# A change to a kernel

A Trainium2 kernel in raw Bass. Each change is traced through the code before it is run; then its result is given, and at the end why.

## The inputs

From the reference program:

~~~python
D_MODEL = 1024
BATCH = 1
SEQ = 128
DEPTH = 2
DEC_BATCH = 1
DEC_SEQ = 128
PAST_LEN = 128
GRID_W = 64
N_MIXERS = 2
N_ATTN_LAYERS = (DEPTH + N_MIXERS - 1) // N_MIXERS
N_CONV_LAYERS = DEPTH // N_MIXERS
N_HEADS = 8
HEAD_DIM = 64
V_DIM = 2 * HEAD_DIM
ROPE_THETA = 10000.0
Q_BLOCK = 128
CONV_WIDTH = 31
N_EXPERTS = 16
N_GROUPS = 4
EXPERTS_PER_GROUP = N_EXPERTS // N_GROUPS
TOP_K = 2
D_EXPERT = 512
EPS = 1e-6
kernel_name = 'hybrid_diffattn_conformer_moe_prefix_dit_step'
_drawn_inputs = setup_inputs
def setup_inputs(seed: int = 0) -> dict:
    key = jax.random.key(seed)
    ks = list(jax.random.split(key, 40))
    def nrm(i, shape, scale):
        return jax.random.normal(ks[i], shape, jnp.float32) * scale
    D = D_MODEL
    return {
        'x_prompt': nrm(0, (BATCH, SEQ, D), 1.0),
        'x_sample': nrm(1, (DEC_BATCH, DEC_SEQ, D), 1.0),
        'cache_k': nrm(2, (DEC_BATCH, N_ATTN_LAYERS, PAST_LEN, N_HEADS, 2 * HEAD_DIM), 1.0),
        'cache_v': nrm(3, (DEC_BATCH, N_ATTN_LAYERS, PAST_LEN, N_HEADS, V_DIM), 1.0),
        'c': nrm(4, (DEC_BATCH, D), 1.0),
        'c_ctx': nrm(5, (D,), 1.0),
        'norm1_g': 1.0 + nrm(6, (DEPTH, D), 0.02),
        'norm2_g': 1.0 + nrm(7, (DEPTH, D), 0.02),
        'ada_w': nrm(8, (DEPTH, D, 6 * D), 0.5 * D ** -0.5),
        'ada_b': nrm(9, (DEPTH, 6 * D), 0.01),
        'attn_w_qkv': nrm(10, (N_ATTN_LAYERS, D, 3 * D), D ** -0.5),
        'attn_w_o': nrm(11, (N_ATTN_LAYERS, D, D), D ** -0.5),
        'attn_lambda_q1': nrm(12, (N_ATTN_LAYERS, HEAD_DIM), 0.1),
        'attn_lambda_k1': nrm(13, (N_ATTN_LAYERS, HEAD_DIM), 0.1),
        'attn_lambda_q2': nrm(14, (N_ATTN_LAYERS, HEAD_DIM), 0.1),
        'attn_lambda_k2': nrm(15, (N_ATTN_LAYERS, HEAD_DIM), 0.1),
        'attn_subln_g': 1.0 + nrm(16, (N_ATTN_LAYERS, V_DIM), 0.02),
        'conv_w_pw1': nrm(17, (N_CONV_LAYERS, D, 2 * D), D ** -0.5),
        'conv_b_pw1': nrm(18, (N_CONV_LAYERS, 2 * D), 0.01),
        'conv_w_dw': nrm(19, (N_CONV_LAYERS, CONV_WIDTH, D), CONV_WIDTH ** -0.5),
        'conv_b_dw': nrm(20, (N_CONV_LAYERS, D), 0.01),
        'conv_ln_g': 1.0 + nrm(21, (N_CONV_LAYERS, D), 0.02),
        'conv_ln_b': nrm(22, (N_CONV_LAYERS, D), 0.01),
        'conv_w_pw2': nrm(23, (N_CONV_LAYERS, D, D), D ** -0.5),
        'conv_b_pw2': nrm(24, (N_CONV_LAYERS, D), 0.01),
        'router_w': nrm(25, (D, N_EXPERTS), D ** -0.5),
        'router_bias': nrm(26, (N_EXPERTS,), 0.01),
        'moe_w_gate': nrm(27, (DEPTH, N_EXPERTS, D, D_EXPERT), D ** -0.5),
        'moe_w_up': nrm(28, (DEPTH, N_EXPERTS, D, D_EXPERT), D ** -0.5),
        'moe_w_down': nrm(29, (DEPTH, N_EXPERTS, D_EXPERT, D), D_EXPERT ** -0.5),
        'final_norm_g': 1.0 + nrm(30, (D,), 0.02),
    }
def setup_inputs(seed=0):
    import zlib
    import numpy as np
    out = dict(_drawn_inputs(seed))
    spreads = {}
    factors = {'norm1_g': 2.8,
     'attn_lambda_q2': 8.396,
     'attn_subln_g': 3.379,
     'conv_b_pw1': 18.183,
     'conv_b_dw': 11.588,
     'conv_ln_g': 10.573,
     'conv_ln_b': 30.456,
     'conv_b_pw2': 8.0,
     'final_norm_g': 7.506,
     'cache_k': 8.0,
     'cache_v': 8.0}
    for name, (base, spread) in spreads.items():
        noise = np.random.default_rng([zlib.crc32(name.encode()), seed]).standard_normal(out[name].shape)
        drawn = base * np.exp(spread * noise) if base else spread * noise
        out[name] = jnp.asarray(drawn.astype(out[name].dtype))
    for name, factor in factors.items():
        out[name] = (out[name] * factor).astype(out[name].dtype)
    return out
~~~

## The kernel

This version passes the check below. Parts that the changes do not touch are left out, as marked.

~~~python
from contextlib import ExitStack
import numpy as np
import concourse.bass as bass
from concourse import mybir
F32 = mybir.dt.float32
F32R = mybir.dt.float32r
I32 = mybir.dt.int32
ALU = mybir.AluOpType
ACT = mybir.ActivationFunctionType
AX = mybir.AxisListType.X
P = 128
D = 1024
DC = D // P
T = 128
HT = T // 2
NH = 8
# ... lines 17 to 20 left out
FC = FE // P
# ... lines 22 to 60 left out
def constants():
# ... lines 62 to 72 left out
    cols = np.tile(np.arange(grid_w, dtype=np.float32), T // grid_w)
    n_freq = HD // 4
    inv = (np.float32(10000.0) ** (-np.arange(n_freq, dtype=np.float32) / np.float32(n_freq))).astype(np.float32)
    ang = np.stack([rows[:, None] * inv, cols[:, None] * inv], axis=1).astype(np.float32)
# ... lines 77 to 99 left out
def blocks_ahead(e):
    for step, what in ((e, "D1"), (e, "U0"), (e, "U1"), (e + 1, "G0"), (e + 1, "G1"), (e + 1, "D0")):
        exists = (e > 0 or step > 0) and what != NATIVE and step <= NE and (step > 0 if what[0] == "D" else step < NE)
        yield expert_place(step, what) if exists else None
def trunk_kernel(nc, a, y_prompt, y_sample, new_k, new_v):
    ctx = ExitStack()
    with ctx:
        base = 16512
        place = [base]
        def at(name, off, shape, dt=F32):
            return nc.alloc_sbuf_tensor_at(name, shape, dt, offset=off)
# ... lines 111 to 118 left out
        split_at = take(6 * 8192)
        w_hi = at("w_hi", split_at, [P, HI, 4, 512], F32R)
        x = sb("x", [P, 2, D])
        h_at = take(8192)
        h = at("h", h_at, [P, 2, D])
        hT_lo = at("hT_lo", h_at, [P, DC, 2, T], F32R)
        mod_at = take(6 * 4096)
        mod = at("mod", mod_at, [P, 6, D])
        hT_at = take(8192)
        hT = at("hT", hT_at, [P, DC, 2, T])
        hT_hi = at("hT_hi", hT_at, [P, DC, 2, T], F32R)
        hTm = at("hTm", hT_at, [P, DC, 2, P])
# ... lines 131 to 136 stand in the diff
        yl = at("yl", mod_at + 4096, [P, 2, 512], F32R)
        g_lo = at("g_lo", mod_at + 8192, [SLOTS, FE])
        g_sum = at("g_sum", mod_at + 10240, [SLOTS, FE])
        g_silu = at("g_silu", mod_at + 12288, [SLOTS, FE])
        u_lo = at("u_lo", mod_at + 14336, [SLOTS, FE])
        u_sum = at("u_sum", mod_at + 16384, [SLOTS, FE])
# ... lines 143 to 147 left out
        cache_v_sb = at("cache_v_sb", moe_at, [P, D])
        qkv = at("qkv", split_at, [P, 2, 3 * D])
        qT = at("qT", split_at + 24576, [P, NH, 2, T])
        kT = at("kT", split_at + 32768, [P, NH, 2, T])
        cache_k_sb = at("cache_k_sb", split_at + 40960, [P, D])
        ckT = at("ckT", split_at + 45056, [P, NH, T])
        probs = at("probs", split_at, [P, 2, 512])
# ... lines 155 to 161 stand in the diff
        conv_act = at("conv_act", split_at + 26496, [P, DC, 2, 2, HT])
        mean = at("mean", split_at + 34688, [P, 2 * T])
        rstd_c = at("rstd_c", split_at + 35712, [P, 2 * T])
        sig = at("sig", split_at + 36736, [P, 2, 2 * T])
        wdw_rows = at("wdw_rows", split_at + 38784, [KW, D])
        over_w = at("over_w", split_at, [P, 6, 4, 512])
        over_p = at("over_p", moe_at, [P, 2, SLOTS])
        over_pT = at("over_pT", moe_at + 512, [SLOTS, 2, P])
        over_x = at("over_x", hT_at, [P, DC, SLOTS])
        over_aT = at("over_aT", hT_at + 2048, [P, FC, SLOTS])
        over_y = at("over_y", mod_at, [SLOTS, D])
        over_t = at("over_t", mod_at + 4096, [P, 2, D])
# ... lines 174 to 185 left out
        stat = sb("stat", [P, 72])
# ... lines 187 to 196 left out
        bank = [ctx.enter_context(nc.psum_tensor(f"bank{i}", [P, 512], F32)) for i in range(8)]
        ACC, G, U, DN, X = bank[0:4], bank[4], bank[5], bank[6], bank[7]
        def sem(name):
            return ctx.enter_context(nc.semaphore(name))
# ... lines 201 to 204 left out
        in_first, in_x, in_vec = sem("in_first"), sem("in_x"), sem("in_vec")
        in_cache_k, in_cache_v, in_wdw = sem("in_cache_k"), sem("in_cache_v"), sem("in_wdw")
        out_kv, out_y = sem("out_kv"), sem("out_y")
        act_chain, dve_chain = sem("act_chain"), sem("dve_chain")
        cond_silu, condT_ready = sem("cond_silu"), sem("condT_ready")
# ... lines 210 to 216 stand in the diff
        hT_low = sem("hT_low")
        hT_mm, hT_act, hT_dve = sem("hT_mm"), sem("hT_act"), sem("hT_dve")
        x_mix, x_add, x_moe = sem("x_mix"), sem("x_add"), sem("x_moe")
        qkv_c, qkv_l, roped = sem("qkv_c"), sem("qkv_l"), sem("roped")
        qk_mm, qkT_act, qkT_dve = sem("qk_mm"), sem("qkT_act"), sem("qkT_dve")
        scores_mm, max_done, exp_done = sem("scores_mm"), sem("max_done"), sem("exp_done")
        combined, pT_mm, pT_evac = sem("combined"), sem("pT_mm"), sem("pT_evac")
        pv_mm, o_evac, o_normed, oT_mm, oT_evac = (sem("pv_mm"), sem("o_evac"), sem("o_normed"),
# ... lines 225 to 245 left out
        def high(sc, n, i=None):
# ... lines 247 to 250 left out
            sc.activation(w_hi[:, HI_SLOT[n], :, :], ring[:, n % RING, :, :], ACT.Copy).then_inc(hi_done, 1)
        def low(ve, n, i=None):
# ... lines 253 to 258 left out
        def ada_block(layer, n):
            src = a["ada_w"][layer].rearrange("(p c) n -> p c n", c=DC)
            g, hf = n // 2, n % 2
            return src[:, 4 * hf:4 * hf + 4, g * 512:(g + 1) * 512]
        def qkv_block(n):
            src = a["attn_w_qkv"][0].rearrange("(p c) n -> p c n", c=DC)
            g, hf = n // 2, n % 2
            return src[:, 4 * hf:4 * hf + 4, g * 512:(g + 1) * 512]
        def wo_block(n):
            src = a["attn_w_o"][0].rearrange("(c p) n -> p c n", p=P)
            g, hf = n // 2, n % 2
            return src[:, 4 * hf:4 * hf + 4, g * 512:(g + 1) * 512]
        PW1_ORDER = [0, 2, 1, 3]
        def pw1_block(n):
            src = a["conv_w_pw1"][0].rearrange("(p c) n -> p c n", c=DC)
            g, hf = PW1_ORDER[n // 2], n % 2
            return src[:, 4 * hf:4 * hf + 4, g * 512:(g + 1) * 512]
        def pw2_block(n):
            src = a["conv_w_pw2"][0].rearrange("(c p) n -> p c n", p=P)
            g, hf = n // 2, n % 2
            return src[:, 4 * hf:4 * hf + 4, g * 512:(g + 1) * 512]
        def expert_block(layer, e, what):
            half = int(what[1])
            if what[0] == "D":
                src = a["moe_w_down"][layer, e].rearrange("(p c) n -> p c n", c=FC)
                return src[:, :, 512 * half:512 * half + 512]
            src = a["moe_w_gate" if what[0] == "G" else "moe_w_up"][layer, e].rearrange("(p c) f -> p c f", c=DC)
            return src[:, 4 * half:4 * half + 4, :]
# ... lines 287 to 291 left out
        def evac_transposed(copy, ni, t, q):
            src = bank[2 * t + q][:, :]
            if ni % 2:
                return copy(hTm[:, 4 * q:4 * q + 4, t, :], src.rearrange("p (c i) -> p c i", c=4))
            return copy(transposed(hT if ni else hT_hi, q, t), src.rearrange("p (c g i) -> p c g i", c=4, g=2))
# ... lines 297 to 306 left out
        FIRST = [
# ... lines 308 to 314 left out
        SMALL = [
# ... lines 316 to 327 left out
        X_ROWS = [(x[HT * g:HT * g + HT, t, :], mixed((xp, xl)[g], t, g)) for t in range(2) for g in range(2)]
        IN_FIRST, IN_VEC = 16 * len(FIRST), 16 * len(SMALL)
        @block.sync
        def _(sp):
            def load(n, src, i=None):
                sp.dma_start(ring[:, n % RING, :, :], src).then_inc(landed[n % RING], 16)
            def free(n, i=None):
                if n >= 0:
                    sp.wait_ge(pe_used, lin(i, RING, n + 1))
            def moe_stream(layer):
                def expert_step(e0, i=None):
                    e = lin(i, 2, e0)
                    for what in ("G0", "G1", "D0", "D1", "U0", "U1"):
                        if (what[0] == "D" and e0 == 0) or (what[0] != "D" and e0 == NE):
# ... lines 342 to 344 left out
                        load(n, expert_block(layer, e - 1 if what[0] == "D" else e, what))
                expert_step(0)
                expert_step(1)
                with sp.Fori(0, 6) as i:
# ... lines 349 to 352 left out
            def overflow(layer):
                sp.wait_ge(routed, 3 * layer + 3)
                n_over = sp.value_load(flag[0:1, 0:1], min_val=0, max_val=1)
                with sp.If(n_over > 0):
                    o = over[layer]
                    for r in range(OVER):
                        with sp.Fori(0, NE) as e:
                            sp.wait_ge(o["dve"], e * OV_DVE + (r * NE * OV_DVE + 1))
                            for j, what in enumerate(("G0", "G1", "U0", "U1", "D0", "D1")):
                                sp.dma_start(over_w[:, j, :, :], expert_block(layer, e, what)).then_inc(o["w"], 16)
            for dst, src in COND:
                sp.dma_start(dst, src).then_inc(in_cond, 16)
            for layer, proj, n_proj, out, n_out in ((0, qkv_block, QKV_BLOCKS, wo_block, WO_BLOCKS),
                                                    (1, pw1_block, PW1_BLOCKS, pw2_block, PW2_BLOCKS)):
# ... lines 367 to 372 stand in the diff
                for n in range(ADA_BLOCKS):
                    free(BASE_ADA2[layer] + n - RING)
                    load(BASE_ADA2[layer] + n, ada_block(layer, ADA_BLOCKS + n))
                for n in range(n_out):
                    free(BASE_OUT[layer] + n - RING)
                    load(BASE_OUT[layer] + n, out(n))
                moe_stream(layer)
                overflow(layer)
            sp.wait_ge(h_ready, 10)
            for t in range(2):
                sp.dma_start(mixed(y_prompt[0], t, 0), h[0:HT, t, :]).then_inc(out_y, 16)
                sp.dma_start(mixed(y_sample[0], t, 1), h[HT:P, t, :]).then_inc(out_y, 16)
            sp.wait_ge(out_y, 64)
            sp.wait_ge(out_kv, 32)
        @block.tensor
        def _(pe):
            def row_bcast(out, r, stop):
                return pe.matmul(out, ident[0:R_ALL, r:r + 1].broadcast_to([R_ALL, P]), rows[:, :],
                                 start=True, stop=stop)
            def adaln(layer):
# ... lines 393 to 407 left out
                def fold(n):
# ... lines 409 to 411 left out
                    if n == 0 and layer == 0:
                        pe.wait_ge(in_first, IN_FIRST)
# ... lines 414 to 416 left out
                    if n in (2, 3):
                        row_bcast(bank[4 + n][:, :], R_G1[layer] + n - 2, True).then_inc(ada_gmm, 1)
# ... lines 419 to 423 left out
            def ada2_chunk(layer, c):
# ... lines 425 to 427 left out
                if k == 0:
                    if n == 0:
                        pe.wait_ge(condM_ready, layer + 1)
                    if n >= len(ADA2_BANKS[layer]):
                        pe.wait_ge(ada2_evac, 6 * layer + n - len(ADA2_BANKS[layer]) + 1)
# ... lines 433 to 439 left out
            def ada2_weights(layer):
                pe.wait_ge(ada2_evac, 6 * layer + 6)
                for q in range(2):
                    row_bcast(bank[2 + q][:, :], R_G2[layer] + q, True).then_inc(ada_gmm, 1)
# ... lines 444 to 474 left out
            def qk_transposes():
                pe.wait_ge(qkv_c, 6)
                pe.wait_ge(in_cache_k, 16)
                for m, (what, g, q) in enumerate(QK_ITEMS):
# ... lines 479 to 482 left out
                    for k in range(4):
                        hd = 4 * q + k
                        src = (cache_k_sb[:, hd * P:(hd + 1) * P] if what == 2
                               else qkv[:, g, what * D + hd * P:what * D + (hd + 1) * P])
                        mm = pe.transpose(bank[m % 4][:, k * P:(k + 1) * P], src, ident)
# ... lines 488 to 513 left out
            def pv(un):
                hd, g = un // 2, un % 2
                pe.wait_ge(pT_evac, un + 1)
                if un:
                    pe.wait_ge(o_evac, un)
                for kc in range(g + 1):
                    val = (cache_v_sb[:, hd * P:(hd + 1) * P] if kc < g
                           else qkv[:, g, 2 * D + hd * P:2 * D + (hd + 1) * P])
# ... lines 522 to 524 left out
            def attention():
                qkv_proj()
                qk_transposes()
                for un in range(2 * NH + 2):
                    if un < 2 * NH:
                        scores(un)
                    for k in range(3 * (un % 3), min(3 * (un % 3) + 3, DC)):
                        ada2_chunk(0, DC * (un // 3) + k)
                    if 1 <= un <= 2 * NH:
# ... lines 534 to 543 stand in the diff
                            mm = pe.transpose(bank[2 * g + q][:, k * P:(k + 1) * P],
# ... lines 545 to 551 stand in the diff
                        wait_block(pe, b)
                        for k in range(4):
                            for t in range(2):
                                c = 4 * hf + k
                                mm = pe.matmul(bank[4 + 2 * n + t][:, :], oT[:, c, t, :],
                                               ring[:, b % RING, k, :], start=(c == 0), stop=(c == DC - 1))
                        mm.then_inc(pe_used, 1)
            def convolution():
# ... lines 560 to 572 left out
                        for c in range(DC):
                            mm = pe.matmul(bank[2 * n + k // 2][:, (k % 2) * 256:(k % 2) * 256 + 256],
                                           ring[:, (b + c // 4) % RING, c % 4, k * P:(k + 1) * P],
                                           hT[:, c, :, :], start=(c == 0), stop=(c == DC - 1))
                            if k == 3 and c % 4 == 3:
                                mm.then_inc(pe_used, 1)
# ... lines 579 to 584 stand in the diff
                mm.then_inc(sum_mm, 1)
                pe.wait_ge(squared, 1)
                for c in range(DC):
# ... lines 588 to 594 stand in the diff
                        row_bcast(bank[4 + 2 * n + t][:, :], R_PW2 + n, False)
                    for hf in range(2):
                        b = BASE_OUT[1] + 2 * n + hf
                        wait_block(pe, b)
                        for k in range(4):
                            for t in range(2):
# ... lines 601 to 618 left out
            def experts(layer):
# ... lines 620 to 655 left out
                def down(e0, hf, i=None):
# ... lines 657 to 660 left out
                    split_product(DN[:, :], lambda c: actT[:, c, :], expert_place(e0, f"D{hf}"), i, 0, True, True)
# ... lines 662 to 712 left out
            def overflow(layer):
                o = over[layer]
                n_over = pe.value_load(flag[0:1, 0:1], min_val=0, max_val=1)
                with pe.If(n_over > 0):
                    for r in range(OVER):
                        with pe.Fori(0, NE) as e:
# ... lines 719 to 747 left out
                                                   start=(c == 0), stop=(c == FC - 1))
                            mm.then_inc(o["pe"], 1)
                            dve_at(10)
                            for t in range(2):
                                for hf in range(2):
# ... lines 753 to 759 stand in the diff
                pe.wait_ge(ada_gcopy, 2 * layer + 2)
                if layer == 0:
                    pe.wait_ge(in_vec, IN_VEC)
                    pe.transpose(X[:, 0:V_ALL], chan_rows[:, :], ident[0:V_ALL, 0:V_ALL]).then_inc(chan_mm, 1)
                transpose_h(2 * layer)
# ... lines 765 to 779 left out
        def _(sc):
            def square_sums(ni):
                for t in range(2):
                    sc.activation(h[:, t, :], x[:, t, :], ACT.Square,
                                  accum_out=stat[:, t:t + 1]).then_inc(ssq, 1)
                sc.wait_ge(ms_ready, ni + 1)
                sc.activation(stat[:, 4:6], stat[:, 2:4], ACT.Sqrt).then_inc(rms_ready, 1)
            def evac_hT(ni):
                for q in range(2):
                    sc.wait_ge(hT_mm, 4 * ni + q + 1)
                    evac_transposed(lambda o, i_: sc.activation(o, i_, ACT.Copy), ni, 0, q).then_inc(hT_act, 1)
            def adaln(layer):
                if layer:
                    sc.wait_ge(x_moe, layer)
                def part(n):
# ... lines 795 to 797 left out
                    sc.activation(ada_part[:, n % 2, :], bank[n % 2][:, :], ACT.Copy).then_inc(part_evac, 1)
                def weights(n):
                    if n in (2, 3):
                        sc.wait_ge(ada_gmm, 4 * layer + n - 1)
                        sc.activation(mod[:, 1, (n - 2) * 512:(n - 1) * 512], bank[4 + n][:, :],
                                      ACT.Copy).then_inc(ada_gcopy, 1)
                for n in range(8):
# ... lines 805 to 811 left out
                    if n == 4:
                        if layer == 0:
                            sc.wait_ge(in_x, 64)
# ... lines 815 to 818 left out
            def first_experts_high(layer):
                if layer == 0:
                    sc.wait_ge(out_kv, 32)
                for what in ("G0", "G1", "U0"):
                    high(sc, BASE_MOE[layer] + expert_place(0, what))
            def ada2_cond(layer):
# ... lines 825 to 830 stand in the diff
                              ada2_bank(layer, n)[:, :], ACT.Copy).then_inc(ada2_evac, 1)
            def attention():
                for n in range(7):
                    if 1 <= n < 6:
                        high(sc, BASE_PROJ[0] + 2 * n)
                        high(sc, BASE_PROJ[0] + 2 * n + 1)
# ... lines 837 to 840 left out
                    sc.activation(qkv[:, 0, n * 512:(n + 1) * 512], bank[4 + 2 * (n % 2)][:, :],
                                  ACT.Copy).then_inc(qkv_c, 1)
                sc.wait_ge(qkv_c, 6)
                ada2_cond(0)
                sc.dma_start(new_k, qkv[:, 0, D:2 * D]).then_inc(out_kv, 16)
                sc.dma_start(new_v, qkv[:, 0, 2 * D:3 * D]).then_inc(out_kv, 16)
                for m in range(0, len(QK_ITEMS), 2):
# ... lines 848 to 850 left out
                    sc.activation(qk_target(m), bank[m % 4][:, :], ACT.Copy).then_inc(qkT_act, 1)
                for un in range(2 * NH + 2):
                    if un and un % 3 == 0:
                        ada2_copy(0, un // 3 - 1)
                    if un < 2 * NH:
# ... lines 856 to 862 left out
                        for m in range(2):
                            sc.activation(probs[:, un % 2, m * 256:m * 256 + w],
                                          bank[4 + 2 * (un % 2) + m][:, 0:w], ACT.Exp,
                                          bias=stat[:, 8 + 2 * (un % 2) + m:9 + 2 * (un % 2) + m],
                                          scale=HD ** -0.5,
                                          accum_out=stat[:, 12 + 2 * (un % 2) + m:13 + 2 * (un % 2) + m])\
                              .then_inc(exp_done, 1)
                    if 1 <= un <= 2 * NH:
                        v = un - 1
                        w = (v % 2 + 1) * P
                        sc.wait_ge(pT_mm, v + 1)
                        if v >= 2:
                            sc.wait_ge(pv_mm, v - 1)
                        sc.activation(probsT[:, v % 2, 0:v % 2 + 1, :], bank[v % 2][:, 0:w],
                                      ACT.Copy).then_inc(pT_evac, 1)
                    if un >= 2:
# ... lines 879 to 888 stand in the diff
                    sc.activation(oT[:, 4 * q:4 * q + 4, :, g * HT:(g + 1) * HT],
                                  bank[m][:, :].rearrange("p (c t i) -> p c t i", c=4, t=2),
                                  ACT.Copy, scale=chan[:, V_SUB:V_SUB + 1]).then_inc(oT_evac, 1)
                first_experts_high(0)
            def convolution():
                for cc in range(DC):
                    q, k = cc // 4, cc % 4
                    sc.wait_ge(pe_used, BASE_PROJ[1] + 4 * q + 4)
                    if cc >= 2:
                        sc.wait_ge(u_done, cc - 1)
                    sc.activation(sig[:, cc % 2, :], bank[4 * q + 2 + k // 2][:, (k % 2) * 256:(k % 2) * 256 + 256],
                                  ACT.Sigmoid, bias=chan[:, V_BPW1 + DC + cc:V_BPW1 + DC + cc + 1])\
                      .then_inc(sig_done, 1)
# ... lines 902 to 907 stand in the diff
                sc.activation(rstd_c[:, :], mean[:, :], ACT.Sqrt).then_inc(std_ready, 1)
                sc.wait_ge(scaled, 1)
                for c in range(DC):
                    sc.activation(conv_act[:, c, :, :, :].rearrange("p t g i -> p g t i"),
                                  conv[:, c, :, :].rearrange("p g (t i) -> p g t i", t=2),
                                  ACT.Silu, bias=chan[:, V_LNB + c:V_LNB + c + 1],
# ... lines 914 to 916 left out
            def experts(layer):
                eo, b0 = NE * layer, BASE_MOE[layer]
                def high_tokens(e0, i=None):
# ... lines 920 to 923 left out
                    sc.activation(xs[:, par, :, 0:SLOTS], X[:, :].rearrange("p (c s) -> p c s", c=DC),
                                  ACT.Copy).then_inc(xs_hi, 1)
                def expert_step(e0, i=None):
# ... lines 927 to 931 left out
                    if e0:
# ... lines 933 to 935 left out
                        sc.activation(u_lo[:, :], U[SLOTS:P, :], ACT.Copy).then_inc(u_low, 1)
                    split()
                    if e0 < NE:
# ... lines 939 to 941 left out
                        sc.activation(g_lo[:, :], G[SLOTS:P, :], ACT.Copy).then_inc(g_low, 1)
                    if e0:
# ... lines 944 to 946 left out
                        sc.activation(actT[:, :, 0:SLOTS], X[:, :].rearrange("p (c s) -> p c s", c=FC)[:, :, 0:SLOTS],
                                      ACT.Copy).then_inc(as_hi, 1)
# ... lines 949 to 963 left out
                    if e0 < NE:
# ... lines 965 to 969 left out
                        sc.activation(selT[:, e0 % 2, :, :], X[:, 0:2 * P], ACT.Copy).then_inc(sel_evac, 1)
                        sc.activation(gate_slot[:, :], X[:, 2 * P:2 * P + 1], ACT.Copy).then_inc(sel_evac, 1)
                    split()
                def high_result(e0, hf, i=None):
                    sc.wait_ge(pe_used, lin(i, RING, b0 + expert_place(e0, f"D{hf}") + 1))
                    if eo + e0 >= 2:
                        sc.wait_ge(scat, lin(i, 4, 2 * (eo + e0 - 2) + hf + 1))
                    sc.activation(yh[:, hf, :], DN[:, :], ACT.Copy).then_inc(yh_done, 1)
# ... lines 978 to 1012 left out
                sc.activation(rs[:, 0, :], G[:, 0:2 * NE], ACT.Sigmoid).then_inc(scores_ready, 1)
                sc.wait_ge(routed, 3 * layer + 3)
                experts(layer)
                overflow(layer)
            sc.wait_ge(x_moe, 2)
# ... lines 1018 to 1024 stand in the diff
            pool.dma_start(cache_v_sb[:, :], a["cache_v"][0, 0].rearrange("t h e -> t (h e)")).then_inc(in_cache_v, 16)
            pool.wait_ge(pe_used, BASE_PROJ[1])
            for lo in (0, PAD + T):
                pool.memset(u_pad[:, :, :, lo:lo + PAD], 0.0).then_inc(pads_zero, 1)
        @block.vector
        def _(ve):
            chain = [0]
            def link(ins):
                chain[0] += 1
                ins.then_inc(dve_chain, 1)
                ve.wait_ge(dve_chain, chain[0])
            def adaln(layer):
# ... lines 1037 to 1040 left out
                for g in range(2):
                    c32 = silu_c[:, g, :].unsqueeze(2).broadcast_to([P, DC, 32])
# ... lines 1043 to 1046 left out
                def finish(n):
                    ve.wait_ge(ada_mm, 6 * layer + n + 1)
                    dst = mod[:, n // 2, (n % 2) * 512:(n % 2) * 512 + 512]
                    src = bank[2 + n % 4][:, :]
                    if n in (2, 3):
                        ve.wait_ge(ada_gcopy, 2 * layer + n - 1)
                        ins = ve.scalar_tensor_tensor(out=dst, in0=src, scalar=1.0, in1=dst,
                                                      op0=ALU.add, op1=ALU.mult)
                    else:
                        ins = ve.tensor_copy(dst, src)
# ... lines 1057 to 1065 left out
                    if n == 5:
                        norm_rows(2 * layer)
                if layer == 0:
                    low(ve, BASE_PROJ[0])
                    low(ve, BASE_PROJ[0] + 1)
            def first_experts_low(layer):
# ... lines 1072 to 1083 stand in the diff
                ve.wait_ge(rms_ready, ni + 1)
                link(ve.reciprocal(stat[:, 6:8], stat[:, 4:6]))
# ... lines 1086 to 1092 stand in the diff
                    link(ve.scalar_tensor_tensor(out=h[:, t, :], in0=x[:, t, :], scalar=stat[:, 6 + t:7 + t],
                                                 in1=mod[:, 3 * w + 1, :], op0=ALU.mult, op1=ALU.mult))
                    ve.tensor_tensor(h[:, t, :], h[:, t, :], mod[:, 3 * w, :], ALU.add).then_inc(h_ready, 1)
            def evac_hT(ni):
                for q in range(2):
                    ve.wait_ge(hT_mm, 4 * ni + 2 + q + 1)
                    evac_transposed(ve.tensor_copy, ni, 1, q).then_inc(hT_dve, 1)
            def add_gated(layer, gate):
                for n in range(2):
                    ve.wait_ge(pe_used, BASE_MOE[layer] - 2 + 2 * n)
                    for t in range(2):
                        cols = slice(n * 512, (n + 1) * 512)
                        link(ve.tensor_tensor(h[:, t, cols], bank[4 + 2 * n + t][:, :], mod[:, gate, cols], ALU.mult))
                        ve.tensor_tensor(x[:, t, cols], x[:, t, cols], h[:, t, cols], ALU.add).then_inc(x_mix, 1)
                ve.wait_ge(x_mix, 4 * layer + 4)
            def vectors():
                ve.wait_ge(in_vec, IN_VEC)
                for k in range(2):
                    link(ve.tensor_tensor(lam_in[:, 2 * k, :], lam_in[:, 2 * k, :], lam_in[:, 2 * k + 1, :], ALU.mult))
                    ve.reduce_sum(lam[:, k:k + 1], lam_in[:, 2 * k, :], AX).then_inc(lam_sums, 1)
                ve.wait_ge(lam_exp, 1)
                link(ve.scalar_tensor_tensor(out=lam[:, 4:5], in0=lam[:, 2:3], scalar=LAMBDA_INIT, in1=lam[:, 3:4],
                                             op0=ALU.add, op1=ALU.subtract))
                ve.wait_ge(chan_mm, 1)
                ve.tensor_copy(chan[:, 0:V_SUB], X[:, 0:V_SUB]).then_inc(chan_ready, 1)
                ve.tensor_scalar(chan[:, V_SUB:V_ALL], X[:, V_SUB:V_ALL], 1.0 - LAMBDA_INIT, None, ALU.mult)\
                  .then_inc(chan_ready, 1)
            def attention():
# ... lines 1121 to 1138 left out
                qk = qkv[:, 1, 0:2 * D].rearrange("p (n a two f) -> p n a two f", n=32, a=2, two=2)
                x1, x2 = qk[:, :, :, 0, :], qk[:, :, :, 1, :]
                cos, sin = (cst[:, c0:c0 + 32].rearrange("p (a f) -> p a f", a=2).unsqueeze(1)
                            .broadcast_to([P, 32, 2, 16]) for c0 in (C_COS, C_SIN))
                s1, s2 = rope_tmp[:, 0], rope_tmp[:, 1]
                ve.tensor_tensor(s1, x1, sin, ALU.mult)
                link(ve.tensor_tensor(s2, x2, sin, ALU.mult))
                ve.tensor_tensor(x1, x1, cos, ALU.mult)
                link(ve.tensor_tensor(x2, x2, cos, ALU.mult))
                ve.tensor_tensor(x1, x1, s2, ALU.subtract)
                ve.tensor_tensor(x2, x2, s1, ALU.add).then_inc(roped, 1)
# ... lines 1150 to 1155 left out
                for un in range(2 * NH + 1):
                    if un < 2 * NH:
# ... lines 1158 to 1160 left out
                        for m in range(2):
                            ins = ve.reduce_max(stat[:, 48 + 2 * b + m:49 + 2 * b + m],
                                                bank[4 + 2 * b + m][:, 0:w], AX)
                        link(ins)
                        ve.tensor_scalar(stat[:, 8 + 2 * b:10 + 2 * b], stat[:, 48 + 2 * b:50 + 2 * b],
                                         -HD ** -0.5, None, ALU.mult).then_inc(max_done, 1)
                    if un:
# ... lines 1168 to 1171 left out
                        link(ve.reciprocal(stat[:, 52 + 2 * b:54 + 2 * b], stat[:, 12 + 2 * b:14 + 2 * b]))
                        link(ve.tensor_tensor(stat[:, 53 + 2 * b:54 + 2 * b], stat[:, 53 + 2 * b:54 + 2 * b],
                                              lam[:, 4:5], ALU.mult))
                        link(ve.tensor_scalar(probs[:, b, 256:256 + w], probs[:, b, 256:256 + w],
                                              stat[:, 53 + 2 * b:54 + 2 * b], None, ALU.mult))
                        ve.scalar_tensor_tensor(out=probs[:, b, 0:w], in0=probs[:, b, 0:w],
                                                scalar=stat[:, 52 + 2 * b:53 + 2 * b],
# ... lines 1179 to 1192 stand in the diff
                for k in range(KW):
                    for ci in range(4):
                        c = 4 * q + ci
                        if k:
                            ve.wait_ge(conv_dve, 4 * (KW * q + k - 1) + ci + 1)
                        shifted = u_pad[:, c, :, k:k + T]
                        if k == 0:
                            ins = ve.tensor_scalar(conv[:, c, :, :], shifted, wdw[:, c, 0:1],
                                                   chan[:, V_BDW + c:V_BDW + c + 1], ALU.mult, ALU.add)
                        else:
                            ins = ve.scalar_tensor_tensor(out=conv[:, c, :, :], in0=shifted,
                                                          scalar=wdw[:, c, k:k + 1], in1=conv[:, c, :, :],
                                                          op0=ALU.mult, op1=ALU.add)
                        ins.then_inc(conv_dve, 1)
            def convolution():
# ... lines 1208 to 1211 left out
                for cc in range(DC):
                    q, k = cc // 4, cc % 4
                    ve.wait_ge(sig_done, cc + 1)
                    ve.scalar_tensor_tensor(out=u_pad[:, cc, :, PAD:PAD + T],
# ... lines 1216 to 1219 left out
                                            op0=ALU.add, op1=ALU.mult).then_inc(u_done, 1)
# ... lines 1221 to 1224 left out
                link(ve.tensor_scalar(mean[:, :], bank[0][:, 0:256], 1.0 / D, None, ALU.mult))
                all_c = conv[:, :, :, :].rearrange("p c g i -> p c (g i)")
                ve.tensor_tensor(all_c, all_c, mean[:, :].unsqueeze(1).broadcast_to([P, DC, 2 * T]),
# ... lines 1228 to 1230 left out
                ve.tensor_scalar(mean[:, :], bank[1][:, 0:256], 1.0 / D, EPS, ALU.mult, ALU.add)\
                  .then_inc(var_ready, 1)
                ve.wait_ge(std_ready, 1)
                link(ve.reciprocal(rstd_c[:, :], rstd_c[:, :]))
                ve.tensor_tensor(all_c, all_c, rstd_c[:, :].unsqueeze(1).broadcast_to([P, DC, 2 * T]),
                                 ALU.mult).then_inc(scaled, 1)
                ada2_scale(1)
                first_experts_low(1)
            def first_max(out, v, n, prio, scratch, top):
                shape = [P, 2, n]
                link(ve.tensor_reduce(top, v, AX, ALU.max))
                link(ve.tensor_tensor(scratch, v, top.unsqueeze(2).broadcast_to(shape), ALU.is_equal))
                link(ve.tensor_tensor(scratch, scratch, prio.unsqueeze(1).broadcast_to(shape), ALU.mult))
                link(ve.tensor_reduce(top, scratch, AX, ALU.max))
                link(ve.tensor_tensor(out, scratch, top.unsqueeze(2).broadcast_to(shape), ALU.is_equal))
            def routing(layer):
# ... lines 1247 to 1252 left out
                link(ve.tensor_tensor(sel, score, bias_b[:, :].unsqueeze(1).broadcast_to([P, 2, NE]), ALU.add))
                s = rs[:, 1, :].rearrange("p (g k) -> p g k", k=4)
                pair = rs[:, 2:4, :].rearrange("p a b -> p (a b)")[:, 0:48].rearrange("p (g k) -> p g k", k=6)
                ve.tensor_tensor(pair[:, :, 0:2], s[:, :, 0:4:2], s[:, :, 1:4:2], ALU.add)
                ve.tensor_tensor(pair[:, :, 2:4], s[:, :, 0:2], s[:, :, 2:4], ALU.add)
                ve.tensor_tensor(pair[:, :, 4:5], s[:, :, 0:1], s[:, :, 3:4], ALU.add)
                link(ve.tensor_tensor(pair[:, :, 5:6], s[:, :, 1:2], s[:, :, 2:3], ALU.add))
                link(ve.tensor_reduce(rs[:, 4, 0:8], pair, AX, ALU.max))
                best = row(6, NG)
                first_max(best, row(4, NG), NG, prio4, row(5, NG), rs[:, 7, 0:2])
                link(ve.tensor_scalar(best, best, BIG, -BIG, ALU.mult, ALU.add))
                v4 = rs[:, 8, :].rearrange("p (g k) -> p g k", k=4)
                link(ve.tensor_tensor(v4, s, rs[:, 6, 0:8].unsqueeze(2).broadcast_to([P, 8, 4]), ALU.add))
                v, one, two = row(8), row(9), row(10)
                first_max(one, v, NE, prio16, row(5), rs[:, 7, 0:2])
                link(ve.scalar_tensor_tensor(out=v, in0=one, scalar=-2.0 * BIG, in1=v, op0=ALU.mult, op1=ALU.add))
                first_max(two, v, NE, prio16, row(5), rs[:, 7, 0:2])
                ve.tensor_tensor(asg[:, :, :], one, two, ALU.add).then_inc(assigned, 1)
                ve.wait_ge(assigned, layer + 1)
                link(ve.tensor_tensor(row(11), score, asg[:, :, :], ALU.mult))
                link(ve.reduce_sum(rs[:, 7, 0:2], row(11), AX))
                link(ve.reciprocal(rs[:, 7, 2:4], rs[:, 7, 0:2]))
                ve.tensor_tensor(gates[:, :, :], row(11), rs[:, 7, 2:4].unsqueeze(2).broadcast_to([P, 2, NE]),
                                 ALU.mult).then_inc(routed, 1)
                link(ve.tensor_scalar(row(9), asg[:, :, :], -FAR, FAR, ALU.mult, ALU.add))
                ve.wait_ge(pos_mm, layer + 1)
                ve.tensor_tensor(pos[:, :, :], row(9), U[:, 0:2 * NE].rearrange("p (t e) -> p t e", t=2),
                                 ALU.add).then_inc(routed, 1)
                link(ve.reduce_max(rs[:, 7, 4:5], U[:, 2 * NE:3 * NE], AX))
                link(ve.tensor_scalar(rs[:, 7, 5:6], rs[:, 7, 4:5], CAP + 0.5, None, ALU.is_gt))
                ve.tensor_copy(flag[:, 0:1], rs[:, 7, 5:6]).then_inc(routed, 1)
                ve.wait_ge(routed, 3 * layer + 3)
            def experts(layer):
# ... lines 1286 to 1304 left out
                def expert_step(e0, i=None):
# ... lines 1306 to 1310 left out
                    if e0:
# ... lines 1312 to 1314 left out
                        ve.tensor_tensor(u_sum[:, :], U[0:SLOTS, :], u_lo[:, :], ALU.add).then_inc(u_folded, 1)
# ... lines 1316 to 1320 left out
                        ve.scalar_tensor_tensor(out=act[0:SLOTS, :], in0=g_silu[:, :], scalar=gate_slot[0:SLOTS, :],
                                                in1=u_sum[:, :], op0=ALU.mult, op1=ALU.mult).then_inc(act_done, 1)
# ... lines 1323 to 1325 left out
                    if e0 < NE:
# ... lines 1327 to 1329 left out
                        ve.tensor_tensor(g_sum[:, :], G[0:SLOTS, :], g_lo[:, :], ALU.add).then_inc(g_folded, 1)
# ... lines 1331 to 1357 left out
                for t in range(2):
                    for hf in range(2):
                        cols = slice(hf * 512, (hf + 1) * 512)
                        link(ve.tensor_tensor(moe_tmp[:, 2 * t + hf, :], ACC[2 * t + hf][:, :], mod[:, 5, cols],
                                              ALU.mult))
                        ve.tensor_tensor(x[:, t, cols], x[:, t, cols], moe_tmp[:, 2 * t + hf, :],
                                         ALU.add).then_inc(x_add, 1)
                ve.wait_ge(x_add, 4 * layer + 4)
            def overflow(layer):
                o = over[layer]
                n_over = ve.value_load(flag[0:1, 0:1], min_val=0, max_val=1)
                with ve.If(n_over > 0):
                    ve.memset(over_g[SLOTS:P, 1, :], 0.0).then_inc(o["dve"], 1)
                    for r in range(OVER):
                        with ve.Fori(0, NE) as e:
# ... lines 1373 to 1379 left out
                            for t in range(2):
                                sig_step(ve.tensor_scalar(over_p[:, t, :], cst[:, C_OVER:C_OVER + SLOTS],
                                                          float(r * SLOTS), pos[:, t, bass.ds(e, 1)],
                                                          ALU.add, ALU.is_equal))
# ... lines 1384 to 1392 left out
                            sig_step(ve.scalar_tensor_tensor(out=over_g[0:SLOTS, 1, :],
                                                             in0=over_g[0:SLOTS, 0, :],
                                                             scalar=gate_slot[0:SLOTS, :], in1=U[0:SLOTS, :],
                                                             op0=ALU.mult, op1=ALU.mult))
# ... lines 1397 to 1403 left out
                            for t in range(2):
                                for hf in range(2):
                                    cols = slice(hf * 512, (hf + 1) * 512)
                                    sig_step(ve.tensor_tensor(over_t[:, t, cols], ACC[2 * t + hf][:, :],
                                                              mod[:, 5, cols], ALU.mult))
                            for t in range(2):
                                for hf in range(2):
                                    cols = slice(hf * 512, (hf + 1) * 512)
                                    sig_step(ve.tensor_tensor(x[:, t, cols], x[:, t, cols],
                                                              over_t[:, t, cols], ALU.add))
# ... lines 1414 to 1431 left out
            for t in range(2):
                for q in range(2):
                    cols = slice(q * 512, (q + 1) * 512)
                    ins = ve.scalar_tensor_tensor(out=h[:, t, cols], in0=x[:, t, cols],
                                                  scalar=stat[:, 6 + t:7 + t], in1=bank[4 + q][:, :],
                                                  op0=ALU.mult, op1=ALU.mult)
# ... lines 1438 to 1443 left out
def kernel(**inputs):
# ... lines 1445 to 1454 left out
    shapes = [(1, T, D), (1, T, D), (1, 1, T, NH, 2 * HD), (1, 1, T, NH, 2 * HD)]
# ... lines 1456 to 1460 left out
~~~

## The check

Each version is built for the chip and then run in the instruction-level simulator with its race detector on. The run must end, and the outputs must be finite and agree with the reference within bounds. A version can fail by a data race, a semaphore race, a deadlock, NaN or inf, wrong values, a read of memory that it has not written, or a refusal by the build. The simulator fills memory that was never written with NaN and refuses most reads of bytes that still belong to an earlier tile. The race detector takes semaphore waits and drains, with what follows from them, as order. Queue order serves between TensorE's matmuls and transposes, except in the row-tile case below; on another engine it does not order a compute instruction's write after an earlier compute instruction's read, whatever the distance. It also counts as data races, when nothing orders them, two engines on one PSUM bank and 32-partition quadrant, reads included; two matmuls from different row tiles of one tiling mode into one bank and quadrant; and two Pool instructions in which different Q7 cores both read or both write the same 16 partitions, the cores being counted from each operand's start partition. A wait on an engine's compute instruction covers its earlier compute instructions. Most reads of SBUF or PSUM bytes last written under another tensor's name are refused, padding included.

## Change 1, to the kernel above

~~~diff
--- before.py
+++ after.py
@@ -131,6 +131,7 @@
         moe_tmp = at("moe_tmp", hT_at, [P, 4, 512])
         condT = at("condT", hT_at, [P, DC, 4, 32], F32R)
         condM = at("condM", hT_at, [P, DC, 2, HT])
+        g2 = at("g2", hT_at + 4096, [P, D])
         ada_part = at("ada_part", hT_at + 4096, [P, 2, 512])
         xs = at("xs", hT_at, [P, 2, DC, P], F32R)
         yh = at("yh", mod_at, [P, 2, 512], F32R)
@@ -155,7 +156,7 @@
         probsT = at("probsT", split_at + 12288, [P, 2, 2, P])
         rope_tmp = at("rope_tmp", split_at + 24576, [P, 2, 32, 2, 16])
         oT = at("oT", split_at + 24576, [P, NH, 2, P])
-        o_sq = at("o_sq", split_at + 32768, [P, 2, D])
+        o_sq = at("o_sq", split_at + 14336, [P, 2, P])
         u_pad = at("u_pad", split_at, [P, DC, 2, T + 2 * PAD])
         conv = at("conv", split_at + 10112, [P, DC, 2, T])
         conv_sq = at("conv_sq", split_at + 18304, [P, DC, 2, T])
@@ -210,7 +211,7 @@
         ada_mm, part_evac, ada_evac = sem("ada_mm"), sem("part_evac"), sem("ada_evac")
         ada_gmm, ada_gcopy = sem("ada_gmm"), sem("ada_gcopy")
         ada2_evac, scale2_done = sem("ada2_evac"), sem("scale2_done")
-        condM_ready = sem("condM_ready")
+        condM_ready, g2_copied = sem("condM_ready"), sem("g2_copied")
         chan_mm, chan_ready = sem("chan_mm"), sem("chan_ready")
         lam_sums, lam_exp = sem("lam_sums"), sem("lam_exp")
         ssq, ms_ready, rms_ready, h_ready = sem("ssq"), sem("ms_ready"), sem("rms_ready"), sem("h_ready")
@@ -367,6 +368,9 @@
                 for n in range(ADA_BLOCKS):
                     free(BASE_ADA1[layer] + n - RING)
                     load(BASE_ADA1[layer] + n, ada_block(layer, n))
+                    if layer == 0 and n == 1:
+                        for dst, src in FIRST:
+                            sp.dma_start(dst, src).then_inc(in_first, 16)
                 for n in range(n_proj):
                     free(BASE_PROJ[layer] + n - RING)
                     load(BASE_PROJ[layer] + n, proj(n))
@@ -534,10 +538,13 @@
                         probs_transpose(un - 1)
                     if un >= 2:
                         pv(un - 2)
-                pe.wait_ge(o_normed, 1)
+                pe.wait_ge(o_evac, 2 * NH)
+                ada2_weights(0)
                 pe.wait_ge(pT_evac, 2 * NH)
-                pe.wait_ge(ada2_evac, 6)
                 for g in range(2):
+                    pe.wait_ge(o_normed, g + 1)
+                    if g:
+                        pe.wait_ge(g2_copied, 2)
                     for q in range(2):
                         for k in range(4):
                             hd = 4 * q + k
@@ -545,7 +552,6 @@
                                               h[:, g, hd * P:(hd + 1) * P], ident)
                         mm.then_inc(oT_mm, 1)
                 pe.wait_ge(oT_evac, 4)
-                ada2_weights(0)
                 for n in range(2):
                     for hf in range(2):
                         b = BASE_OUT[0] + 2 * n + hf
@@ -579,6 +585,7 @@
                 pe.wait_ge(sig_done, 4)
                 for c in range(6 * DC):
                     ada2_chunk(1, c)
+                ada2_weights(1)
                 pe.wait_ge(conv_dve, DC * KW)
                 for c in range(DC):
                     mm = pe.matmul(bank[0][:, 0:256], ones, conv[:, c, :, :], start=(c == 0), stop=(c == DC - 1))
@@ -588,7 +595,6 @@
                     mm = pe.matmul(bank[1][:, 0:256], ones, conv_sq[:, c, :, :], start=(c == 0),
                                    stop=(c == DC - 1))
                 mm.then_inc(var_mm, 1)
-                ada2_weights(1)
                 pe.wait_ge(conv_silu, DC)
                 for n in range(2):
                     for t in range(2):
@@ -753,7 +759,6 @@
                                     mm = pe.matmul(ACC[2 * t + hf][:, :], over_pT[:, t, :],
                                                    over_y[:, hf * 512:(hf + 1) * 512], start=True, stop=True)
                             mm.then_inc(o["pe"], 1)
-            pe.wait_ge(in_first, IN_FIRST)
             for layer in range(2):
                 adaln(layer)
                 pe.wait_ge(ada_evac, 6 * layer + 6)
@@ -825,6 +830,10 @@
                 sc.wait_ge(pe_used, BASE_ADA2[layer])
                 sc.activation(condM[:, :, :, :], silu_c[:, :, :].rearrange("p g c -> p c g").unsqueeze(3)
                               .broadcast_to([P, DC, 2, HT]), ACT.Copy).then_inc(condM_ready, 1)
+            def g2_copy(layer):
+                for q in range(2):
+                    sc.wait_ge(ada_gmm, 4 * layer + 3 + q)
+                    sc.activation(g2[:, q * 512:(q + 1) * 512], bank[2 + q][:, :], ACT.Copy).then_inc(g2_copied, 1)
             def ada2_copy(layer, n):
                 sc.wait_ge(pe_used, BASE_ADA2[layer] + 2 * n + 2)
                 sc.activation(mod[:, 3 + n // 2, (n % 2) * 512:(n % 2) * 512 + 512],
@@ -879,10 +888,14 @@
                         v = un - 2
                         sc.wait_ge(pv_mm, v + 1)
                         sc.activation(h[:, v % 2, (v // 2) * P:(v // 2 + 1) * P], bank[2][:, 0:P],
-                                      ACT.Copy).then_inc(o_evac, 1)
-                ada2_copy(0, 5)
+                                      ACT.Copy)
+                        sc.activation(o_sq[:, v % 2, :], bank[2][:, 0:P], ACT.Square,
+                                      accum_out=stat[:, 16 + NH * (v % 2) + v // 2:17 + NH * (v % 2) + v // 2])\
+                          .then_inc(o_evac, 1)
                 sc.wait_ge(sub_ms, 1)
                 sc.activation(stat[:, 32:48], stat[:, 16:32], ACT.Sqrt).then_inc(sub_rms, 1)
+                ada2_copy(0, 5)
+                g2_copy(0)
                 for m in range(4):
                     g, q = m // 2, m % 2
                     sc.wait_ge(oT_mm, m + 1)
@@ -902,6 +915,7 @@
                 ada2_cond(1)
                 for n in range(6):
                     ada2_copy(1, n)
+                g2_copy(1)
                 sc.wait_ge(centred, 1)
                 sc.activation(conv_sq[:, :, :, :], conv[:, :, :, :], ACT.Square).then_inc(squared, 1)
                 sc.wait_ge(var_ready, 1)
@@ -1018,7 +1032,7 @@
             square_sums(4)
         @block.gpsimd
         def _(pool):
-            for loads, landed_sem in ((FIRST, in_first), (X_ROWS, in_x), (SMALL, in_vec)):
+            for loads, landed_sem in ((X_ROWS, in_x), (SMALL, in_vec)):
                 for dst, src in loads:
                     pool.dma_start(dst, src).then_inc(landed_sem, 16)
             pool.dma_start(cache_k_sb[:, :], a["cache_k"][0, 0].rearrange("t h e -> t (h e)")).then_inc(in_cache_k, 16)
@@ -1072,12 +1086,10 @@
                 for what in ("G0", "G1", "U0"):
                     low(ve, BASE_MOE[layer] + expert_place(0, what))
             def ada2_scale(layer):
-                ve.wait_ge(ada_gmm, 4 * layer + 4)
-                for q in range(2):
-                    cols = slice(q * 512, (q + 1) * 512)
-                    ve.scalar_tensor_tensor(out=mod[:, 4, cols], in0=mod[:, 4, cols], scalar=1.0,
-                                            in1=bank[2 + q][:, :], op0=ALU.add, op1=ALU.mult)\
-                      .then_inc(scale2_done, 1)
+                ve.wait_ge(g2_copied, 2 * layer + 2)
+                ve.wait_ge(ada2_evac, 6 * layer + 6)
+                ve.scalar_tensor_tensor(out=mod[:, 4, :], in0=mod[:, 4, :], scalar=1.0, in1=g2[:, :],
+                                        op0=ALU.add, op1=ALU.mult).then_inc(scale2_done, 1)
             def rms(ni):
                 ve.wait_ge(ssq, 2 * ni + 2)
                 ve.tensor_scalar(stat[:, 2:4], stat[:, 0:2], 1.0 / D, EPS, ALU.mult, ALU.add).then_inc(ms_ready, 1)
@@ -1086,7 +1098,7 @@
             def norm_rows(ni):
                 layer, w = ni // 2, ni % 2
                 if w:
-                    ve.wait_ge(scale2_done, 2 * layer + 2)
+                    ve.wait_ge(scale2_done, layer + 1)
                 else:
                     ve.wait_ge(ada_evac, 6 * layer + 4)
                 for t in range(2):
@@ -1179,14 +1191,13 @@
                                                 in1=probs[:, b, 256:256 + w], op0=ALU.mult,
                                                 op1=ALU.subtract).then_inc(combined, 1)
                 ve.wait_ge(o_evac, 2 * NH)
-                link(ve.tensor_tensor(o_sq[:, :, :], h[:, :, :], h[:, :, :], ALU.mult))
-                link(ve.reduce_sum(stat[:, 16:32], o_sq[:, :, :].rearrange("p g (n e) -> p (g n) e", n=NH), AX))
                 ve.tensor_scalar(stat[:, 16:32], stat[:, 16:32], 1.0 / P, EPS, ALU.mult, ALU.add).then_inc(sub_ms, 1)
                 ve.wait_ge(sub_rms, 1)
                 link(ve.reciprocal(stat[:, 56:72], stat[:, 32:48]))
-                o = h[:, :, :].rearrange("p g (n e) -> p (g n) e", n=NH)
-                ve.tensor_tensor(o, o, stat[:, 56:72].unsqueeze(2).broadcast_to([P, 16, P]), ALU.mult)\
-                  .then_inc(o_normed, 1)
+                for g in range(2):
+                    o = h[:, g, :].rearrange("p (n e) -> p n e", n=NH)
+                    ve.tensor_tensor(o, o, stat[:, 56 + NH * g:56 + NH * (g + 1)].unsqueeze(2)
+                                     .broadcast_to([P, NH, P]), ALU.mult).then_inc(o_normed, 1)
                 ada2_scale(0)
                 first_experts_low(0)
             def depthwise(q):
~~~

### Trace

1. Hunks in order.
 - New `g2` at hT_at+4096, 4096 bytes.
 - `o_sq` moves to split_at+14336 and shrinks to [P, 2, P].
 - New semaphore `g2_copied`.
 - FIRST loads go from the Pool queue to the sync queue, after block n == 1 of layer 0.
 - PE attention: wait on `o_evac`, then `ada2_weights(0)`; the oT transposes wait per g; the later `ada2_weights(0)` goes.
 - PE convolution: `ada2_weights(1)` moves before the `conv_dve` wait.
 - The top-level PE wait on `in_first` goes.
 - ScalarE gains `g2_copy`, and a Square with `accum_out` into stat[16:32]; `ada2_copy(0, 5)` moves after Sqrt.
 - DVE: `ada2_scale` reads g2; `scale2_done` counts one per layer; the DVE square and reduction go; normalisation is split by g.

2. g2 bytes. `condM` is 8·2·64·4 = 4096 bytes at hT_at, so it ends where g2 starts. `ada_part`, `hT`, `hTm`, `moe_tmp` and `xs` do overlap g2. Could g2 be written while PE still reads hT? The write waits on `ada_gmm` from `ada2_weights`, which PE issues after the projection matmuls; `ada2_cond` had also waited on `pe_used` ≥ BASE_ADA2[layer]. The hT reads are over. Both 512-column halves are written under the name g2 before DVE reads all 1024.

3. Who overwrites g2 next? `evac_transposed` for ni = 1 or 3, on ScalarE and DVE. Those wait on `hT_mm`, which needs `h_ready`, which follows `ve.wait_ge(scale2_done, layer + 1)`, and the increment sits on the instruction that reads g2. Every overwrite is behind that read.

4. o_sq bytes. probsT spans 12288 + 2·2·128·4 = 14336, so o_sq at 14336 to 15360 touches its end without overlap. qkv rows are 12288 bytes per group; o_sq falls in group 1, byte 2048 to 3072 of its row, that is q columns 512 to 767. V of group 1 starts at 12288 + 8192 = 20480. Is q still needed? Its readers are the rotation (DVE) and `qk_transposes` (PE). The first o_sq write follows `pv_mm` ≥ 1, later on PE than those transposes, which themselves follow the rotation. The `new_k` and `new_v` DMAs read group 0 only. The old q is dead.

5. Repeated o_sq writes. v = 0 and v = 2 both write slot 0. `pv(2)` has `pe.wait_ge(o_evac, un)` with un = 2, so both first writes have completed; ScalarE then waits `pv_mm` ≥ 3. v = 15 likewise follows v = 13. The later w_hi writes over this area follow `sub_ms`, which follows `o_evac` ≥ 16. Semaphores order all of it.

6. The increment moved from the h copy to the Square. Does a waiter still see h? A wait on an engine's compute instruction covers its earlier compute instructions, so `o_evac` = v + 1 covers the copy, the Square and its accumulator. Bank 2 is rewritten by `pv` only after that count. Under the per-engine order the Trainium skill's PSUM page demands for one bank and quadrant, PE and ScalarE are kept apart.

7. Accumulator indices: v = 0 gives column 16, v = 1 gives 24, v = 2 gives 17, v = 14 gives 23, v = 15 gives 31. That is g-major, as the old "(g n)" order was, and all 16 columns are written. Columns 8 to 15 and 48 to 55 stay apart. The Square sums 128 fp32 values, the same quantity; the Sqrt still follows the 1/P scaling and EPS. DVE reads after `o_evac` ≥ 16.

8. Is there a cycle at the end of attention? ScalarE finishes un = 17, waits `sub_ms`; DVE needs only `o_evac` 16. Then Sqrt, then `ada2_copy(0, 5)`, needing `pe_used` at BASE_ADA2 + 12. PE issues chunks 8·(un//3)+k: un = 0 gives 0–2, un = 8 gives 22–23, un = 17 gives 46–47, so all 48 precede the `o_evac` wait. `ada2_evac` reaches 6, PE writes banks 2 and 3, `ada_gmm` goes 3 then 4, and `g2_copy` has waits `4 * layer + 3 + q` = 3 and 4. The waits unwind without a loop.

9. Banks there. Bank 2 is free by `o_evac` 16. Attention uses banks 0, 1 for probs, 2 for pv, 4 to 7 for scores; the lines naming the ada2 bank are left out, but `ada2_evac` ≥ 6 covers every ScalarE read of it. Transposes for g = 0 write banks 0 and 1, guarded by `pT_evac` 16. For g = 1 they write 2 and 3, after `pe.wait_ge(g2_copied, 2)`. ScalarE reaches the oT evacuations after `g2_copy`, whose matmuls precede the transposes on PE.

10. `o_normed` now rises to 2; PE waits g + 1 before reading h[:, g]. The slices stat[56:64] and stat[64:72] match g. DVE shapes are [P, 8, 128], legal, and the two writes are disjoint.

11. Layer 1. PE waits `sig_done` 4, then runs the ada2 chunks, then `ada2_weights(1)` waits `ada2_evac` 12. Are banks 2 and 3 free? Sigmoid for cc 0 to 3 reads banks 2 and 3 and is covered by `sig_done` 4; any ada2 copy there is covered by the 12. The DVE value operand's line is left out; the PW1 group layout puts values in banks 0 and 1 for cc 0 to 3, and in banks 4 and 5 for cc 4 to 7. `ada_gmm` reaches 7 and 8, matching `g2_copy(1)`.
 ScalarE then waits `centred`, which needs PE's mean matmul after `conv_dve`; PE does not wait on `g2_copied` there, and DVE itself waits on no ScalarE semaphore after the sigmoids until then. `g2_copied` 4 meets DVE's `2 * layer + 2`. The next writers of banks 2 and 3 wait through `h_ready`.

12. `ada2_scale`: both tensor inputs are SBUF and start at partition 0; `ada2_evac` ≥ 12 also orders mod[:, 4]. `scale2_done` is 1 then 2, equal to layer + 1. No other printed line waits on the old count of 2 per layer.

13. FIRST on the sync queue. n = 1 is issued before any ring wait if RING exceeds 1, so the loads cannot wait on a PE held by `in_first`. PE keeps `if n == 0 and layer == 0: pe.wait_ge(in_first, IN_FIRST)` in fold, ahead of its `row_bcast`. Does adaln touch ident or rows before fold(0)? The part matmuls are left out; the printed users are inside fold. Later readers on DVE, such as cos and sin, come after `ada_mm`, which follows fold. The Trainium skill's DMA page makes casting a GpSimd matter; the FIRST list is left out, but ident feeds plain fp32 transposes and rows feeds fp32 matmuls, so no cast appears. Waits use the full total, so completion order does not matter.

14. Weighing: no printed line opens a hazard. The riskiest new access is PE's g = 1 transposes into banks 2 and 3 while ScalarE copies g2 out; `pe.wait_ge(g2_copied, 2)` closes it. What remains is the unseen FIRST contents and early users. The forecast is a pass.

Verdict before the run: it passes the check (chance of passing: 86 in 100).

### Result

The version passed the check.

## Why change 1 passed

A near version read memory that it had not written, or went out of bounds:

~~~text
RuntimeError: Attempt to read data for sbuf tensor qkv_88 (id: 45) accessed memory that's potentially conflicting with
  - o_sq_97 (line 110, 
~~~

From that version to this one:

~~~diff
--- before.py
+++ after.py
@@ -157,5 +157,5 @@
         rope_tmp = at("rope_tmp", split_at + 24576, [P, 2, 32, 2, 16])
         oT = at("oT", split_at + 24576, [P, NH, 2, P])
-        o_sq = at("o_sq", split_at + 20480, [P, 2, P])
+        o_sq = at("o_sq", split_at + 14336, [P, 2, P])
         u_pad = at("u_pad", split_at, [P, DC, 2, T + 2 * PAD])
         conv = at("conv", split_at + 10112, [P, DC, 2, T])
~~~

The easiest place to break was the new home of `o_sq`. It now shares `split_at` bytes with `qkv`, declared `[P, 2, 3 * D]`: 12288 bytes per group, so group 1 starts at 12288 and its v columns (from 2·D) at 12288 + 8192 = 20480, ending at 24576. The Square runs inside the unit loop, while `pv` still reads `qkv[:, g, 2 * D + hd * P:...]` for later heads.

`o_sq = at("o_sq", split_at + 14336, [P, 2, P])` occupies 14336 to 15360: just past `probsT` (12288 + 2048 = 14336) and inside group 1's q columns 512 to 767. Their printed readers are the rotation on VectorE and `qk_transposes`, which precedes the loop on TensorE, and the first Square waits on `pv_mm`.

The near version put `o_sq` at `split_at + 20480`, over v columns 0 to 255 of group 1: heads 0 and 1. The first Square (v = 0) writes columns 0 to 127, head 0's values, which `pv(1)` reads for group 1. The message names a `qkv` read conflicting with `o_sq`; that this read is the likely one follows from the code, since the message names no instruction. The rule, from the check and the message: most reads of bytes last written under another tensor's name are refused.

The trace in hindsight. The forecast was right. Step 4 decided it: 14336 clears `probsT`, lies in q columns 512 to 767 of group 1, and misses v at 20480; all three recount correctly. Step 5's ordering of repeated slots and step 7's columns (16, 24, 17, 23, 31) also recount. Step 9 rested on left-out lines for the ada2 bank, step 11 on the unseen value operand, step 13 on the unseen FIRST list and early users of `ident` and `rows`. The pass settles those doubts for the simulator only; on the chip they are not run.

To carry over. When a scratch buffer is moved over a larger tensor and its write moves into a loop, compute which columns of that tensor it covers and check that no later trip of the loop still reads them.
